# A change to a kernel

A Trainium2 kernel in Tile. Each change is traced through the code before it is run; then its result is given, and at the end why.

## The inputs

From the reference program:

~~~python
D_MODEL = 1024
BATCH = 1
SEQ = 256
DEPTH = 2
CHUNK = 64
Q_BLOCK = 128
N_MEM = 256
EPS = 1e-6
NEG_INF = -1e30
ROPE_THETA = 500000.0
RET_THETA = 10000.0
RET_HEADS = 4
RET_DK = 64
RET_DV = 128
MLA_HEADS = 8
MLA_Q_RANK = 256
MLA_KV_RANK = 128
MLA_NOPE = 64
MLA_ROPE = 32
MLA_DV = 64
DIFF_HEADS = 4
DIFF_HD = 64
DIFF_ROT = DIFF_HD // 4
N_BRANCH = 3
BRANCH_WIDTH = 512
CROSS_HEADS = 4
CROSS_HD = D_MODEL // CROSS_HEADS
D_FF = 2816
IN_SPLITS = (
    RET_HEADS * RET_DK,
    RET_HEADS * RET_DK,
    RET_HEADS * RET_DV,
    RET_HEADS * RET_DV,
    MLA_Q_RANK,
    MLA_KV_RANK + MLA_ROPE,
    2 * DIFF_HEADS * DIFF_HD,
    2 * DIFF_HEADS * DIFF_HD,
    2 * DIFF_HEADS * DIFF_HD,
    N_BRANCH * D_MODEL,
)
IN_WIDTH = sum(IN_SPLITS)
kernel_name = 'hybrid_streaming_encoder_block'
_drawn_inputs = setup_inputs
def setup_inputs(seed: int = 0) -> dict:
    key = jax.random.key(seed)
    ks = jax.random.split(key, 24)
    f32 = jnp.float32
    def dense(k, shape, fan_in):
        return jax.random.normal(k, shape, f32) * (fan_in ** -0.5)
    def gains(k, shape):
        return 1.0 + 0.05 * jax.random.normal(k, shape, f32)
    offsets = jax.random.randint(ks[2], (BATCH, 1), 0, 64) * CHUNK
    positions = (offsets + jnp.arange(SEQ)[None, :]).astype(jnp.int32)
    return {
        'x': jax.random.normal(ks[0], (BATCH, SEQ, D_MODEL), f32),
        'mem': jax.random.normal(ks[1], (BATCH, N_MEM, D_MODEL), f32),
        'positions': positions,
        'ffn1_norms': gains(ks[3], (DEPTH, 2, D_MODEL)),
        'ffn1_w13': dense(ks[4], (DEPTH, D_MODEL, 2 * D_FF), D_MODEL),
        'ffn1_w2': dense(ks[5], (DEPTH, D_FF, D_MODEL), D_FF),
        'mix_norms': gains(ks[6], (DEPTH, 2, D_MODEL)),
        'w_in': dense(ks[7], (DEPTH, D_MODEL, IN_WIDTH), D_MODEL),
        'mla_q_norm': gains(ks[8], (DEPTH, MLA_Q_RANK)),
        'mla_kv_norm': gains(ks[9], (DEPTH, MLA_KV_RANK)),
        'mla_wq_b': dense(ks[10], (DEPTH, MLA_Q_RANK, MLA_HEADS * (MLA_NOPE + MLA_ROPE)), MLA_Q_RANK),
        'mla_wkv_b': dense(ks[11], (DEPTH, MLA_KV_RANK, MLA_HEADS * (MLA_NOPE + MLA_DV)), MLA_KV_RANK),
        'diff_lambda': 0.1 * jax.random.normal(ks[12], (DEPTH, 4, DIFF_HD), f32),
        'w_branch': dense(ks[13], (DEPTH, N_BRANCH, BRANCH_WIDTH, D_MODEL), BRANCH_WIDTH),
        'w_out': dense(ks[14], (DEPTH, D_MODEL, D_MODEL), D_MODEL),
        'cross_norms': gains(ks[15], (DEPTH, 3, D_MODEL)),
        'cross_wq': dense(ks[16], (DEPTH, D_MODEL, D_MODEL), D_MODEL),
        'cross_wkv': dense(ks[17], (DEPTH, D_MODEL, 2 * D_MODEL), D_MODEL),
        'cross_wo': dense(ks[18], (DEPTH, D_MODEL, D_MODEL), D_MODEL),
        'ffn2_norms': gains(ks[19], (DEPTH, 2, D_MODEL)),
        'ffn2_w13': dense(ks[20], (DEPTH, D_MODEL, 2 * D_FF), D_MODEL),
        'ffn2_w2': dense(ks[21], (DEPTH, D_FF, D_MODEL), D_FF),
    }
def setup_inputs(seed=0):
    import zlib
    import numpy as np
    out = dict(_drawn_inputs(seed))
    spreads = {}
    factors = {'mla_q_norm': 8.0, 'mla_kv_norm': 3.642, 'diff_lambda': 5.254}
    for name, (base, spread) in spreads.items():
        noise = np.random.default_rng([zlib.crc32(name.encode()), seed]).standard_normal(out[name].shape)
        drawn = base * np.exp(spread * noise) if base else spread * noise
        out[name] = __import__('jax').numpy.asarray(drawn.astype(out[name].dtype))
    for name, factor in factors.items():
        out[name] = (out[name] * factor).astype(out[name].dtype)
    return out
~~~

## The kernel

This version passes the check below. Parts that the changes do not touch are left out, as marked.

~~~python
import math
from contextlib import ExitStack
from itertools import chain
import numpy as np
import concourse.bass as bass
import concourse.tile as tile
from concourse import mybir
from concourse._compat import with_exitstack
F32 = mybir.dt.float32
F32R = mybir.dt.float32r
BF16 = mybir.dt.bfloat16
I32 = mybir.dt.int32
# ... lines 13 to 15 left out
PSUM = bass.MemoryType.PSUM
P = 128
D = 1024
KD = D // P
SEQ = 256
NT = SEQ // P
DEPTH = 2
D_FF = 2816
EPS = 1e-6
NEG = -2.0 ** 100
# ... lines 26 to 30 left out
RET_H, MLA_H, DIFF_H, X_H = 4, 8, 4, 4
C_RQK, C_RV, C_RG = 0, 512, 1024
C_MLA, C_DQ, C_DK, C_DV, C_GATE = 1536, 1952, 2464, 2976, 3488
W_MLA = 416
ROPE_W = 112
LAMBDA_INIT = [0.8 - 0.6 * math.exp(-0.3 * l) for l in range(DEPTH)]
def _kn(name, idx, k0, nk, cols):
    return (name, idx, k0, nk, cols)
def _chunk(name, idx, cols):
    return [_kn(name, idx, k, 2, cols) for k in range(0, KD, 2)]
def _ffn_blocks(f, l):
    w13, w2 = f"{f}_w13", f"{f}_w2"
    out = {("w13", 0): _chunk(w13, (l,), [(2560, 2816), (D_FF + 2560, D_FF + 2816)]), ("w2", 0): [_kn(w2, (l,), k, 1, [(0, D)]) for k in (20, 21)]}
    for c in range(1, 6):
        o = (c - 1) * 512
        out["g", c] = _chunk(w13, (l,), [(o, o + 512)])
# ... lines 47 to 52 stand in the diff
    n = w.shape[-1]
    return w.reshape(-1, 4, 32, n).transpose(0, 2, 1, 3).reshape(-1, n)
def _lay(inputs, blk):
    name, idx, k0, nk, cols = blk
    w = inputs[name][idx]
    if name in ("ffn1_w2", "ffn2_w2") or name == "w_branch" and idx[1] < 2:
        w = _turned(w)
    parts = [w[k0 * P:(k0 + nk) * P, a:b].reshape(nk, P, b - a) for a, b in cols]
    a = np.concatenate(parts, axis=2) if len(parts) > 1 else parts[0]
    return np.ascontiguousarray(a.transpose(1, 0, 2)).reshape(-1)
def _blk_width(blk):
    return blk[3] * sum(b - a for a, b in blk[4])
class Stream:
    def __init__(self):
        self.blocks = []
        self.off = {}
        self.size = 0
    def place(self, blk):
        if blk not in self.off:
            self.off[blk] = self.size
            self.blocks.append(blk)
            self.size += P * _blk_width(blk)
        return self.off[blk]
def _freeze(blk):
    name, idx, k0, nk, cols = blk
    return (name, idx, k0, nk, tuple(cols))
@with_exitstack
def hybrid_encoder(ctx: ExitStack, tc: tile.TileContext, stream: Stream, t: dict, out: bass.AP):
    nc = tc.nc
    ws = t["ws"]
    const = ctx.enter_context(tc.tile_pool(name="const", bufs=1))
# ... lines 84 to 86 left out
    wk = ctx.enter_context(tc.tile_pool(name="wk", bufs=2))
    st = ctx.enter_context(tc.tile_pool(name="st", bufs=48))
    xp = ctx.enter_context(tc.tile_pool(name="xp", bufs=1))
    dram = ctx.enter_context(tc.tile_pool(name="dram", bufs=4, space=bass.MemoryType.DRAM))
    pps = ctx.enter_context(tc.tile_pool(name="pps", bufs=8, space=PSUM))
    def ps_tile():
        return pps.tile([P, 512], F32, tag="ps", name="ps")
    def stat(n=1):
        return st.tile([P, n], F32, tag="st", name="st", padded_shape=[P, 8])
    x = [xp.tile([P, D], F32, name=f"x{i}") for i in range(NT)]
    ident = const.tile([P, P], F32, name="ident")
    gain0 = stat(KD)
# ... lines 99 to 101 left out
    nc.scalar.activation(stat(), mhalf[:, :1], AF.Silu)
    zero = wk.tile([P, 512], F32R, tag="t", name="zero")
    nc.vector.memset(zero.bitcast(F32), 0.0)
    idle = ps_tile()
    for _ in range(14):
        nc.tensor.matmul(idle, lhsT=zero[:, :P], rhs=zero, start=True, stop=True)
    def gain_tile(ap, n=D):
# ... lines 109 to 111 left out
    def rsq(ss, n=1, eps=EPS, c=1.0):
        a, b = stat(n), stat(n)
        nc.gpsimd.tensor_scalar(out=a, in0=ss, scalar1=eps, scalar2=c, op0=ALU.add, op1=ALU.mult)
        nc.gpsimd.tensor_tensor(out=b, in0=a, in1=mhalf[:, :n], op=ALU.pow)
        return b
    def mean_sq(src, n):
        ss = stat()
        junk = wk.tile([P, D], BF16, tag="junk", name="junk", bufs=1)
        nc.scalar.activation(junk[:, :n], src, AF.Square, scale=1.0 / math.sqrt(n), accum_out=ss)
        return ss
    def split(h, l, src, scale=None):
        if scale is None:
            nc.scalar.activation(h, src, AF.Copy)
            nc.vector.tensor_tensor(out=l, in0=src, in1=h.bitcast(F32), op=ALU.subtract)
        else:
            nc.scalar.activation(h, src, AF.Copy, scale=scale)
            nc.vector.scalar_tensor_tensor(out=l, in0=src, scalar=scale, in1=h.bitcast(F32), op0=ALU.mult, op1=ALU.subtract)
    def load(blk, parts=1):
        blk = _freeze(blk)
        w = _blk_width(blk)
        off = stream.place(blk)
        raw = wp.tile([P, w], F32, tag="raw", name="raw", padded_shape=[P, BLK])
        h = hp.tile([P, w], F32R, tag="wh", name="wh", padded_shape=[P, BLK])
        l = hp.tile([P, w], F32R, tag="wl", name="wl", padded_shape=[P, BLK])
        for n in range(parts):
            c = slice(n * w // parts, (n + 1) * w // parts)
            nc.sync.dma_start(out=raw[:, c], in_=ws[off:off + P * w].rearrange("(p e) -> p e", p=P)[:, c])
            split(h[:, c], l[:, c], raw[:, c])
        nk = blk[3]
        return (h.rearrange("p (k n) -> p k n", k=nk), l.rearrange("p (k n) -> p k n", k=nk))
    queue = []
    def defer(fn, pieces=1):
        queue.append(fn if pieces == 1 else lambda: defer(fn, pieces - 1))
# ... lines 145 to 156 left out
        for _ in gen:
# ... lines 158 to 168 left out
    def mm3(o, ah, al, bh, bl, first, last):
        mm2(o, ah, bh, bl, first)
        nc.tensor.matmul(o, lhsT=al, rhs=bh, start=False, stop=last)
    def gemm_chunk(o, aT, blocks, j0=0, total=None, low_last=False):
        tiles = [(bh[:, k, :], bl[:, k, :]) for bh, bl in blocks for k in range(bh.shape[1])]
        total = total or len(tiles)
        for k, (bh, bl) in enumerate(tiles):
# ... lines 176 to 180 left out
        for k, (bh, bl) in enumerate(tiles if low_last else []):
# ... lines 182 to 197 left out
        o, tiles, r = [ps_tile() for _ in range(NT)], [], []
# ... lines 199 to 234 left out
    def gemm_rows(o, n, aT, j, blk, first, last):
        bh, bl = blk
        c = slice(n * 512, n * 512 + 512)
        mm3(o, aT[0][:, j, :], aT[1][:, j, :], bh[:, 0, c], bl[:, 0, c], first, last)
    def transposes(src, n, rows=P):
        p = ps_tile()
        for i in range(n):
            nc.tensor.transpose(p[:rows, i * P:(i + 1) * P], src[:, i * rows:(i + 1) * rows], ident)
        return p
    def two(pool, tag, k):
        return [tuple(pool.tile([P, k, P], F32R, tag=f"{tag}{part}{i}", name=f"{tag}{part}{i}") for part in "hl") for i in range(NT)]
    xT = two(xp, "xT", KD)
    def into_T(dst, j0, src, nblk, scale=None):
        p = transposes(src, nblk)
        pv = p[:, :nblk * P].rearrange("p (k t) -> p k t", k=nblk)
        split(dst[0][:, j0:j0 + nblk, :], dst[1][:, j0:j0 + nblk, :], pv, scale)
    def turn(src, nk, use, c=4, halves=1, by=nc.gpsimd):
# ... lines 252 to 268 left out
    def into(dst, part=slow_split):
# ... lines 270 to 277 left out
    def boundary(i, y, pg, ng, c):
        parts, tt = [], []
        def half(h):
            cc = slice(h * 512, h * 512 + 512)
            parts.append(stat())
            junk = wk.tile([P, D], BF16, tag="junk", name="junk", bufs=1)
            nc.scalar.activation(junk[:, :512], y[h], AF.Square, scale=math.sqrt(c / D), accum_out=parts[h])
            tt.append(wk.tile([P, 512], F32, tag="t", name="t"))
# ... lines 286 to 333 left out
    def ffn(f, l, r, pg, ng, beside=lambda: None):
        b = _ffn_blocks(f, l)
        with tc.tile_pool(name="ff", bufs=2) as ff:
# ... lines 337 to 354 left out
            if first:
                with tc.tile_pool(name="first", bufs=1) as pool:
# ... lines 357 to 360 left out
            for c in range(1, 6):
                if c > 1 or first:
                    blocks = [load(k) for k in b["g", c]]
                    for i in range(NT):
                        gate[c, i] = ps_tile()
                        gemm_chunk(gate[c, i], xT[i], blocks)
                blocks = [load(k) for k in b["u", c]]
                for i in range(NT):
                    o = ps_tile()
                    gemm_chunk(o, xT[i], blocks)
                    gated(i, c, gate[c, i], o, r[i])
                if c < 5:
                    for n, k in enumerate(b["w2", c - 1]):
                        blk = load(k)
# ... lines 375 to 381 left out
            for c in (4, 5):
                aT = [gT[c, i] for i in range(NT)]
                work += [(aT, n, k) for n, k in enumerate(b["w2", c])]
            return finish(accs, work, pg, ng, 4.0)
    cs = const.tile([P, NT, 2, ROPE_W], F32, name="cs")
    def rope_tables():
        with tc.tile_pool(name="rt", bufs=1) as rt:
# ... lines 389 to 399 left out
            k, k1, k0 = (rt.tile([P, NT * n], F32, name=f"k{j}") for j in range(3))
            rest, parts = 2 * math.pi, []
            lows = [2 * math.pi, 2.4492935982947064e-16]
            for _ in range(4):
                e = math.floor(math.log2(rest))
                c = math.floor(rest / 2.0 ** (e - 11)) * 2.0 ** (e - 11)
                parts.append(c)
                rest -= c
            parts.append(rest + lows[1])
            def round_to(dst, src, bits, scale=1.0):
                m = 1.5 * 2.0 ** (23 + bits)
                if scale != 1.0:
                    nc.vector.tensor_scalar(out=dst, in0=src, scalar1=scale, scalar2=None, op0=ALU.mult)
                    src = dst
                nc.vector.tensor_scalar(out=dst, in0=src, scalar1=m, scalar2=None, op0=ALU.add)
                nc.vector.tensor_scalar(out=dst, in0=dst, scalar1=m, scalar2=None, op0=ALU.subtract)
            def take(digit, cs_):
                for c in cs_:
                    nc.vector.scalar_tensor_tensor(out=a, in0=digit, scalar=-c, in1=a, op0=ALU.mult, op1=ALU.add)
            for digits in ((22, 11, 0), (0,)):
                round_to(k, a, 0, 1.0 / (2 * math.pi)) if len(digits) == 1 else nc.vector.tensor_scalar(
                    out=k, in0=a, scalar1=1.0 / (2 * math.pi), scalar2=None, op0=ALU.mult)
                for bits in digits:
                    if len(digits) == 1:
                        take(k, parts[:4])
# ... lines 425 to 427 left out
                    take(k1, parts)
# ... lines 429 to 432 left out
            nc.scalar.activation(hs, ang, AF.Sin, scale=0.5)
            nc.vector.tensor_tensor(out=hs, in0=hs, in1=hs, op=ALU.mult)
            nc.vector.tensor_scalar(out=hs, in0=hs, scalar1=-2.0, scalar2=1.0, op0=ALU.mult, op1=ALU.add)
            o = 0
            for w in (32, 16, 8):
                s = slice(o, o + w)
                d0, d1 = slice(2 * o, 2 * o + w), slice(2 * o + w, 2 * o + 2 * w)
                nc.vector.tensor_copy(out=cs[:, :, 0, d0], in_=hs[:, :, s])
                nc.vector.tensor_copy(out=cs[:, :, 0, d1], in_=hs[:, :, s])
                nc.vector.tensor_scalar(out=cs[:, :, 1, d0], in0=sn[:, :, s], scalar1=-1.0, scalar2=None, op0=ALU.mult)
                nc.vector.tensor_copy(out=cs[:, :, 1, d1], in_=sn[:, :, s])
                o += w
    hidden = const.tile([64, 64], F32, name="hidden")
    nc.vector.memset(hidden, NEG)
    def softmax_parts(pool, parts, w, bufs=E_BUFS):
        n = sum(s.shape[1] for s in parts)
        nm, sums = stat(n), stat(n)
        e = pool.tile([P, n, 256], F32, tag="e", name="e", bufs=bufs)
        h = 0
        for s in parts:
            m = s.shape[1]
            nc.vector.tensor_reduce(out=nm[:, h:h + m], in_=s, axis=AX.X, op=ALU.max, negate=True)
            for j in range(m):
# ... lines 456 to 461 stand in the diff
        return parts, [parts[h // m][:, h % m, :] for h in range(n)]
    def mixer(l, r, pg, ng):
        with ExitStack() as es:
            mp = es.enter_context(tc.tile_pool(name="mp", bufs=2))
            m1 = es.enter_context(tc.tile_pool(name="m1", bufs=1))
            li = LAMBDA_INIT[l]
# ... lines 468 to 473 stand in the diff
                nc.scalar.activation(dst, src, AF.Copy, scale=scale)
            def project(a, b, use):
                blocks = [load(k) for k in _chunk("w_in", (l,), [(a, b)])]
                for i in range(NT):
                    o = ps_tile()
                    gemm_chunk(o[:, :b - a], xT[i], blocks)
                    use(i, o)
                    yield
            def transpose_to(dst, src, rows=P):
                def go():
                    p = transposes(src, 4, rows)
                    evac(dst, p[:rows].rearrange("p (h t) -> p h t", h=4))
                defer(go)
            def turn_to(dst, src, c, halves):
                turn(src, 4, lambda m: nc.gpsimd.tensor_copy(out=dst.rearrange("p h (a t) -> p a h t", a=4), in_=m), c, halves)
            def run(*gens):
                for g in gens:
                    for _ in g:
                        pass
            def rope(dst, src, tab):
                h, d = src.shape[1], src.shape[2]
                a, b = (big(f"tmp{j}")[:, :h * d].rearrange("p (h d) -> p h d", h=h) for j in "ab")
                half = d // 2
                bc = lambda s, w: s.unsqueeze(1).to_broadcast([P, h, w])
# ... lines 498 to 505 stand in the diff
                    nc.gpsimd.tensor_scalar(out=c[i], in0=r[i], scalar1=s, scalar2=None, op0=ALU.mult)
                r2.append(stat())
                nc.gpsimd.tensor_tensor(out=r2[i], in0=r[i], in1=r[i], op=ALU.mult)
                csr.append(m1.tile([P, 2, ROPE_W], F32, name=f"csr{i}"))
# ... lines 510 to 516 stand in the diff
            def gate(b, n):
                pair = mp.tile([P, NT, 512], F32, tag="e", name="tg", bufs=E_BUFS)
                def use(i, o):
                    tg[b, n, i] = pair[:, i, :]
                    nc.scalar.activation(tg[b, n, i], o, AF.Tanh, scale=rh[i])
                c0 = C_GATE + b * D + n * 512
                yield from project(c0, c0 + 512, use)
            def branch(b, n, y):
                blocks = [load(_kn("w_branch", (l, b), k, 2, [(n * 512, n * 512 + 512)])) for k in (0, 2)]
                for i in range(NT):
                    o = ps_tile()
                    gemm_chunk(o, y[i], blocks)
                    g = tg[b, n, i]
                    if b == 0:
                        z[i, n] = m1.tile([P, 512], F32, tag=f"z{i}{n}", name="z")
                        nc.vector.scalar_tensor_tensor(out=z[i, n], in0=g, scalar=1.0, in1=o, op0=ALU.add, op1=ALU.mult)
                    else:
                        nc.vector.scalar_tensor_tensor(out=g, in0=g, scalar=1.0, in1=o, op0=ALU.add, op1=ALU.mult)
                        nc.vector.tensor_tensor(out=z[i, n], in0=z[i, n], in1=g, op=ALU.add)
                    if b == 2:
                        defer(lambda i=i, n=n: into_T(xT[i], 4 * n, z[i, n], 4, scale=0.5), 2)
                yield
# ... lines 539 to 542 left out
            def new_yT():
                return [tuple(mp.tile([P, 4, P], F32R, tag=f"yT{i}{part}", name=f"yT{i}{part}") for part in "hl") for i in range(NT)]
            def head_norm(o, n, w, pre_sq=None, c=1.0):
                sq = big("rot")
                nc.scalar.activation(sq, o, AF.Square)
                ss = stat(n)
                nc.vector.tensor_reduce(out=ss, in_=sq.rearrange("p (h d) -> p h d", h=n), axis=AX.X, op=ALU.add)
                if pre_sq is not None:
                    s1, ss = ss, stat(n)
                    nc.gpsimd.tensor_tensor(out=ss, in0=s1, in1=pre_sq, op=ALU.mult)
                a = stat(n)
                nc.gpsimd.tensor_scalar(out=a, in0=ss, scalar1=1.0 / w, scalar2=None, op0=ALU.mult)
                return rsq(a, n, c=c)
            rT = m1.tile([P, 4, SEQ], F32, tag="kd", name="rT")
            rv = [m1.tile([P, 512], F32, tag=f"v{i}", name=f"rv{i}") for i in range(NT)]
            rg = [m1.tile([P, 512], F32, tag=f"qd{i}", name=f"rg{i}") for i in range(NT)]
            def use_rqk(i, o):
                rot = big("rot")
                rope(heads(rot, 64), heads(o, 64), csr[i][:, :, :64])
                transpose_to(rT[:, :, i * P:(i + 1) * P], rot)
            def use_rg(i, o):
# ... lines 564 to 587 stand in the diff
            dqT = [m1.tile([P, DIFF_H, P], F32, tag=f"qd{i}", name=f"dqT{i}") for i in range(NT)]
            dkT = m1.tile([P, DIFF_H, SEQ], F32, tag="kd", name="dkT")
            dv = [m1.tile([P, 512], F32, tag=f"v{i}", name=f"dv{i}") for i in range(NT)]
            def use_dqk(which):
                def use(i, o):
                    rot = big("rot")
                    evac(rot, o, r[i] if which else r8[i])
                    rope(heads(rot, 64)[:, :, :16], heads(o, 64)[:, :, :16], csr[i][:, :, 96:] if which else csd[i])
                    turn_to(dkT[:, :, i * P:(i + 1) * P] if which else dqT[i], rot, 2, 2)
                return use
            y_ret, y_mla = new_yT(), new_yT()
            def retention():
                oo = [ps_tile() for _ in range(NT)]
                sd = {}
                def scores(h):
                    if h % 2:
                        return
                    pair = [ps_tile() for _ in range(2)]
                    for k in range(NT):
                        for e, s in enumerate(pair):
# ... lines 608 to 610 left out
                    for e, s in enumerate(pair):
                        dec = big("tmpb")[:, :384]
                        nc.sync.dma_start(out=dec, in_=t["c_decay"][:, h + e, :])
                        sd[h + e] = big("tmpa")[:, :384]
                        nc.vector.tensor_tensor(out=sd[h + e], in0=s[:, :384], in1=dec, op=ALU.mult)
                def values(h):
                    c = slice(h * P, (h + 1) * P)
                    nc.tensor.matmul(oo[0][:, c], lhsT=sd[h][:, :P], rhs=rv[0][:, c], start=True, stop=True)
                    nc.tensor.matmul(oo[1][:, c], lhsT=sd[h][:, P:256], rhs=rv[0][:, c], start=True, stop=False)
                    nc.tensor.matmul(oo[1][:, c], lhsT=sd[h][:, 256:], rhs=rv[1][:, c], start=False, stop=True)
                yield from skew([[lambda h=h: scores(h), lambda h=h: values(h)] for h in range(RET_H)])
                for i in range(NT):
                    f = head_norm(oo[i], RET_H, 128)
                    f2 = stat(RET_H)
                    nc.gpsimd.tensor_scalar(out=f2, in0=f, scalar1=rh[i], scalar2=None, op0=ALU.mult)
                    yi = big("rot")
                    nc.vector.tensor_tensor(out=yi, in0=oo[i], in1=rg[i], op=ALU.mult)
# ... lines 628 to 667 stand in the diff
                         project(C_DV, C_DV + 512, lambda i, o: evac(dv[i], o, r[i])),
                         branches(0, y_ret), gates(1), branches(1, y_mla), gates(2))
            weave(pairs(expand()), retention(), fill=fill)
            def latent():
                steps = []
                for i in range(NT):
                    c = {}
                    steps += [[lambda i=i, c=c, g=g, fn=fn: fn(i, c, g) for fn in (scores, probs, values)] for g in range(2)]
                    steps[-1].append(lambda i=i, c=c: turn(c["y"], 4, into(y_mla[i])))
# ... lines 677 to 685 stand in the diff
                    c["rs"] = stat(MLA_H)
                    c["op"] = ps_tile()
                nc.vector.reciprocal(out=c["rs"][:, 4 * g:4 * g + 4], in_=c["sums", g])
                c["pT", g] = mp.tile([P, NT, 512], F32, tag="pT", name="pT", bufs=1)
                for k in range(i + 1):
                    p = ps_tile()
                    for h in range(4):
                        nc.tensor.transpose(p[:, h * P:(h + 1) * P], c["e", g][:, h, k * P:(k + 1) * P], ident)
                    nc.vector.tensor_copy(out=c["pT", g][:, k, :], in_=p)
            def values(i, c, g):
                op = c["op"]
                for h in range(4):
                    cc = slice((4 * g + h) * 64, (4 * g + h) * 64 + 64)
                    for k in range(i + 1):
                        nc.tensor.matmul(op[:, cc], lhsT=c["pT", g][:, k, h * P:(h + 1) * P], rhs=mv[k][:, 4 * g + h, :], start=k == 0, stop=k == i)
                if g == 1:
                    c["y"] = big("rot")
                    nc.vector.tensor_tensor(out=heads(c["y"], 64), in0=heads(op, 64), in1=c["rs"].unsqueeze(2).to_broadcast([P, MLA_H, 64]), op=ALU.mult)
            weave(latent(), fill=fill)
            lp = heads(big("rot")[:, :256], 64)
# ... lines 706 to 708 left out
            ls, le, nlam = stat(2), stat(2), m1.tile([P, 1], F32, name="nlam")
            nc.vector.tensor_reduce(out=ls, in_=lpv[:, :, 0, :], axis=AX.X, op=ALU.add)
# ... lines 711 to 714 left out
            def differential():
                steps = []
                for i in range(NT):
                    c = {}
                    steps += [[lambda i=i, c=c, g=g, fn=fn: fn(i, c, g) for fn in (dscores, dprobs, dvalues)] for g in range(2)]
                    steps[-1].append(lambda i=i, c=c: into_T(y_diff[i], 0, c["y"], 4))
                yield from skew(steps)
            def dscores(i, c, g):
                w = P * (i + 1)
                parts = [ps_tile()[:, :2 * w].rearrange("p (h w) -> p h w", h=2) for _ in range(2)]
                for h in range(2):
# ... lines 726 to 734 stand in the diff
                c["e", g] = e, sums = softmax_parts(mp, parts, w)
                rs, cf = stat(4), stat(2)
                nc.vector.reciprocal(out=rs, in_=sums)
                nc.gpsimd.tensor_copy(out=c["r1"][:, 2 * g:2 * g + 2], in_=rs[:, :2])
                nc.vector.scalar_tensor_tensor(out=cf, in0=sums[:, :2], scalar=nlam, in1=rs[:, 2:], op0=ALU.mult, op1=ALU.mult)
                for h in range(2):
                    nc.vector.scalar_tensor_tensor(out=e[:, h, :w], in0=e[:, 2 + h, :w], scalar=cf[:, h:h + 1], in1=e[:, h, :w], op0=ALU.mult, op1=ALU.add)
            def dprobs(i, c, g):
                e = c["e", g][0]
                p = ps_tile()
                pv = p.rearrange("p (k h t) -> p k h t", k=2, h=2)
                for h in range(2):
                    for k in range(i + 1):
                        nc.tensor.transpose(pv[:, k, h, :], e[:, h, k * P:(k + 1) * P], ident)
                c["pT", g] = pT = mp.tile([P, 512], F32, tag="pT", name="pT", bufs=1, padded_shape=[P, D])
                nc.vector.tensor_copy(out=pT[:, :(i + 1) * 256], in_=p[:, :(i + 1) * 256])
            def dvalues(i, c, g):
                op = c["op"]
                pTv = c["pT", g].rearrange("p (k h t) -> p k h t", k=2, h=2)
                for h in range(2):
                    cc = slice((2 * g + h) * P, (2 * g + h + 1) * P)
                    for k in range(i + 1):
                        nc.tensor.matmul(op[:, cc], lhsT=pTv[:, k, h, :], rhs=dv[k][:, cc], start=k == 0, stop=k == i)
                if g == 1:
                    q1, f2 = stat(DIFF_H), stat(DIFF_H)
# ... lines 760 to 762 left out
                    c["y"] = big("rot")
                    nc.vector.tensor_tensor(out=heads(c["y"], P), in0=heads(op, P), in1=f2.unsqueeze(2).to_broadcast([P, DIFF_H, P]), op=ALU.mult)
            mem = [xp.tile([P, KD, SEQ], F32R, tag=f"big{n}", name="mem") for n in range(2)]
            weave(differential(), fill=fill)
            weave(chain(fill, branches(2, y_diff)), memory(l, mem))
            work = [(xT, n, k) for n, k in enumerate(_rows("w_out", (l,), 8))]
            return finish(new_accs(), work, pg, ng, 1.0, True), mem
    def memory(l, mem):
        g = wp.tile([P, D], F32, tag="raw", name="mgain")
        nc.sync.dma_start(out=g, in_=t["cross_norms"][l, 2].partition_broadcast(P))
        for i in range(NT):
            m = wp.tile([P, D], F32, tag="raw", name="m")
            nc.sync.dma_start(out=m, in_=t["mem"][i * P:(i + 1) * P, :])
            rm = rsq(mean_sq(m, D))
            nc.vector.scalar_tensor_tensor(out=m, in0=m, scalar=rm, in1=g, op0=ALU.mult, op1=ALU.mult)
            c = slice(i * P, (i + 1) * P)
            yield
            for h in range(2):
                into_T((mem[0][:, :, c], mem[1][:, :, c]), 4 * h, m[:, h * 512:h * 512 + 512], 4)
            yield
    def cross(l, r, mem, pg, ng):
        with ExitStack() as es:
            cp = es.enter_context(tc.tile_pool(name="cp", bufs=2))
            c1 = es.enter_context(tc.tile_pool(name="c1", bufs=1))
            mh, ml = mem
            kT = [c1.tile([P, KD, SEQ], F32R, name=f"xkT{part}") for part in "hl"]
            def to_T(dst, j0, i, o, scale=1.0, soon=False):
                qs = cp.tile([P, 512], F32, tag="qs", name="qs")
                tiles = [d[:, j0:j0 + 4, i * P:(i + 1) * P] for d in dst]
                if soon:
                    nc.scalar.activation(qs.rearrange("p (k j c) -> p k c j", k=4, c=4), o.rearrange("p (k c j) -> p k c j", k=4, c=4), AF.Copy, scale=scale)
                    defer(lambda: into_T(tiles, 0, qs, 4))
                else:
                    nc.scalar.activation(qs, o, AF.Copy, scale=scale)
                    turn(qs, 4, into(tiles))
            def of_memory(col, use):
                for n in range(2):
                    c0 = col + n * 512
                    blocks = [load(k) for k in _chunk("cross_wkv", (l,), [(c0, c0 + 512)])]
                    for i in range(NT):
                        o = ps_tile()
                        gemm_chunk(o, (mh[:, :, i * P:(i + 1) * P], ml[:, :, i * P:(i + 1) * P]), blocks)
                        use(n, i, o)
                        yield
            for _ in of_memory(0, lambda n, i, o: to_T(kT, 4 * n, i, o)):
                pass
            qT = [c1.tile([P, KD, SEQ], F32R, name=f"xqT{part}") for part in "hl"]
            r16 = []
            for i in range(NT):
                r16.append(stat())
                nc.gpsimd.tensor_scalar(out=r16[i], in0=r[i], scalar1=1.0 / 16, scalar2=None, op0=ALU.mult)
            for n in range(2):
                blocks = [load(k) for k in _chunk("cross_wq", (l,), [(n * 512, n * 512 + 512)])]
                for i in range(NT):
                    o = ps_tile()
                    gemm_chunk(o, xT[i], blocks)
                    to_T(qT, 4 * n, i, o, r16[i], True)
            v = [[c1.tile([P, D], F32R, name=f"xv{part}{i}") for part in "hl"] for i in range(NT)]
            pT = [c1.tile([P, NT, X_H, SEQ], F32R, name=f"xpT{part}") for part in "hl"]
            es_ = {}
            def scores(i):
                parts, s = score_tiles(X_H, 256)
                for h in range(X_H):
                    for d in range(2):
                        j, c = 2 * h + d, slice(i * P, (i + 1) * P)
                        mm3(s[h], qT[0][:, j, c], qT[1][:, j, c], kT[0][:, j, :], kT[1][:, j, :], d == 0, d == 1)
                es_[i], sums = softmax_parts(cp, parts, 256, 2)
                rs = stat(X_H)
# ... lines 831 to 833 left out
            def probs(i):
                for k in range(NT):
                    p = ps_tile()
                    for h in range(X_H):
                        nc.tensor.transpose(p[:, h * P:(h + 1) * P], es_[i][:, h, k * P:(k + 1) * P], ident)
                    split(*(d[:, k, :, i * P:(i + 1) * P] for d in pT), p.rearrange("p (h t) -> p h t", h=X_H))
            fill = of_memory(D, lambda n, i, o: split(*(d[:, n * 512:n * 512 + 512] for d in v[i]), o))
            next(fill)
            weave(skew([[lambda i=i: scores(i), lambda i=i: probs(i)] for i in range(NT)]), fill)
            for h in range(X_H):
                p = ps_tile().rearrange("p (d t) -> p d t", d=2)
                for d in range(2):
                    c = slice((2 * h + d) * P, (2 * h + d + 1) * P)
                    for k in range(NT):
                        mm3(p[:, d, :], v[k][0][:, c], v[k][1][:, c], pT[0][:, k, h, :], pT[1][:, k, h, :], k == 0, k == 1)
                for i in range(NT):
                    split(*(d[:, 2 * h:2 * h + 2, :] for d in xT[i]), p[:, :, i * P:(i + 1) * P])
            work = [(xT, n, k) for n, k in enumerate(_rows("cross_wo", (l,), 8))]
# ... lines 852 to 859 left out
def _constants():
    inv = []
    for dim, theta in ((64, 10000.0), (32, 500000.0), (16, 500000.0)):
        e = np.arange(0, dim, 2, dtype=np.float32) / np.float32(dim)
        inv.append(np.float32(1) / (theta ** e.astype(np.float64)).astype(np.float32))
    lg = np.log(np.float32(1.0) - np.float32(2.0) ** (np.float32(-5.0) - np.arange(RET_H, dtype=np.float32)))
    m, n = np.arange(P)[:, None], np.arange(SEQ)[None, :]
    decay = np.zeros((P, RET_H, 384), np.float32)
    for h in range(RET_H):
# ... lines 869 to 885 stand in the diff
def kernel(**inputs):
    import concourse.bacc as _bacc
    from concourse.bass_utils import run_bass_kernel_spmd as _run
    inputs = {k: np.asarray(v) for k, v in inputs.items()}
    nc = _bacc.Bacc("TRN2", target_bir_lowering=False, num_devices=1, dynamic_dma_scratch_size=1024)
    arrays = {"x": inputs["x"][0], "mem": inputs["mem"][0]}
    for name in _SMALL:
        arrays[name] = inputs[name][0] if name == "positions" else inputs[name]
    arrays["gain0"] = inputs["ffn1_norms"][0, 0].reshape(KD, P).T
    arrays["xT"] = arrays["x"].reshape(NT, P, KD, P).transpose(3, 0, 2, 1)
    arrays |= _constants()
    args = {}
    for name, a in arrays.items():
        arrays[name] = a = np.ascontiguousarray(a)
        args[name] = nc.dram_tensor(f"in_{name}", a.shape, mybir.dt.from_np(a.dtype), kind="ExternalInput").ap()
    args["ws"] = nc.dram_tensor("in_ws", (WS_SIZE,), F32, kind="ExternalInput").ap()
    out = nc.dram_tensor("out_0_dram", (SEQ, D), F32, kind="ExternalOutput").ap()
# ... lines 903 to 905 left out
    ws = np.empty(WS_SIZE, np.float32)
    for blk in stream.blocks:
# ... lines 908 to 913 left out
    return np.asarray(r.results[0]["out_0_dram"]).reshape(1, SEQ, D)
~~~

## The check

Each version is built for the chip and then run in the instruction-level simulator with its race detector on. The run must end, and the outputs must be finite and agree with the reference within bounds. A version can fail by a data race, a semaphore race, a deadlock, NaN or inf, wrong values, a read of memory that it has not written, or a refusal by the build. The simulator fills memory that was never written with NaN and refuses most reads of bytes that still belong to an earlier tile. Tile gives a tile its slot at its first write; tiles of one tag take their slots in the order in which the code first writes them, while other ready work may be reordered; a deadlock over slots is found when the kernel is built.

## Change 1, to the kernel above

~~~diff
--- before.py
+++ after.py
@@ -47,6 +47,9 @@
         out["u", c] = _chunk(w13, (l,), [(D_FF + o, D_FF + o + 512)])
         out["w2", c] = [_kn(w2, (l,), 4 * (c - 1) + k, 1, [(0, D)]) for k in range(4)]
     return out
+BLOCK_HEADS = [4 * g + h + e for g in range(2) for h in range(2) for e in (0, 2)]
+def _per_head(d, a, b, order):
+    return [(h * d + a, h * d + b) for h in order]
 def _rows(name, idx, nk):
     return [_kn(name, idx, k, 1, [(0, D)]) for k in range(nk)]
 def _turned(w):
@@ -456,6 +459,10 @@
                 nc.scalar.activation(e[:, h, :w], s[:, j, :], AF.Exp, bias=nm[:, h:h + 1], accum_out=sums[:, h:h + 1])
                 h += 1
         return e, sums
+    def mask(parts, w):
+        for part in parts:
+            late = part[:64, :, w - 64:]
+            nc.vector.tensor_tensor(out=late, in0=late, in1=hidden.unsqueeze(1).to_broadcast([64, 2, 64]), op=ALU.add)
     def score_tiles(n, w):
         m = n if n * w <= 512 else 2
         parts = [ps_tile()[:, :m * w].rearrange("p (h w) -> p h w", h=m) for _ in range(n // m)]
@@ -468,6 +475,7 @@
             gq = m1.tile([P, 384], F32, name="gq")
             nc.sync.dma_start(out=gq[:, :256], in_=t["mla_q_norm"][l].partition_broadcast(P))
             nc.sync.dma_start(out=gq[:, 256:], in_=t["mla_kv_norm"][l].partition_broadcast(P))
+            nc.scalar.activation(gq[:, :256], gq[:, :256], AF.Copy, scale=96.0 ** -0.5)
             def big(tag):
                 return mp.tile([P, 512], F32, tag=tag, name=tag, bufs=4 if tag == "rot" else 2)
             def evac(dst, src, scale=1.0):
@@ -498,8 +506,10 @@
                 nc.vector.tensor_tensor(out=a, in0=src, in1=bc(tab[:, 0, :], d), op=ALU.mult)
                 nc.vector.tensor_tensor(out=b[:, :, :half], in0=src[:, :, half:], in1=bc(tab[:, 1, :half], half), op=ALU.mult)
                 nc.vector.tensor_tensor(out=b[:, :, half:], in0=src[:, :, :half], in1=bc(tab[:, 1, half:], half), op=ALU.mult)
+                if dst.shape[1] > h:
+                    a, b = (s.to_broadcast([P, dst.shape[1], d]) for s in (a, b))
                 nc.vector.tensor_tensor(out=dst, in0=a, in1=b, op=ALU.add)
-            csr, csd, csq, r2, r8, rh = [], [], [], [], [], []
+            csr, csd, r2, r8, rh = [], [], [], [], []
             for i in range(NT):
                 for c, s in ((r8, 0.125), (rh, 0.5)):
                     c.append(stat())
@@ -510,7 +520,6 @@
                 nc.gpsimd.tensor_scalar(out=csr[i], in0=cs[:, i], scalar1=r[i], scalar2=None, op0=ALU.mult)
                 csd.append(m1.tile([P, 2, 16], F32, name=f"csd{i}"))
                 nc.gpsimd.tensor_scalar(out=csd[i], in0=cs[:, i, :, 96:], scalar1=r8[i], scalar2=None, op0=ALU.mult)
-                csq.append(m1.tile([P, 2, 32], F32, name=f"csq{i}"))
             def heads(ap, d):
                 return ap.rearrange("p (h d) -> p h d", d=d)
             z, tg = {}, {}
@@ -564,24 +573,31 @@
                 th = big("rot")
                 nc.scalar.activation(th, o, AF.Tanh, scale=rh[i])
                 nc.vector.scalar_tensor_tensor(out=rg[i], in0=th, scalar=1.0, in1=o, op0=ALU.add, op1=ALU.mult)
-            cT = [tuple(m1.tile([P, 3, P], F32R, tag=f"z{i}{n}", name="cT", padded_shape=[P, 4, P]) for n in range(2)) for i in range(NT)]
-            fq, fkv, kr = [], [], []
+            cq, cl, ckv = (m1.tile([P, 2, SEQ], F32R, tag=f"z{n}", name="cT") for n in ("00", "01", "10"))
+            cTh, cTl = [cq[:, 0, :], cq[:, 1, :], ckv[:, 0, :]], [cl[:, 0, :], cl[:, 1, :], ckv[:, 1, :]]
+            lat = [xp.tile([P, KD, SEQ], F32, tag=f"big{n}", name="lat") for n in range(2)]
+            qnT, knT, qrT, krT = lat[0][:, :4, :], lat[1][:, :4, :], lat[0][:, 4:6, :], lat[0][:, 6, :]
             def use_mla(i, o):
-                cg = big("rot")[:, :384]
-                nc.vector.tensor_tensor(out=cg, in0=o[:, :384], in1=gq, op=ALU.mult)
-                defer(lambda: into_T(cT[i], 0, cg, 3))
-                kr.append(m1.tile([P, 1, 32], F32, name=f"kr{i}"))
-                rope(kr[i], o[:, 384:W_MLA].unsqueeze(1), csr[i][:, :, 64:96])
-                for a, n, f, c in ((0, 256, fq, 96.0), (256, 128, fkv, 1.0)):
-                    ss = stat()
+                tok = slice(i * P, (i + 1) * P)
+                cg = big("rot")
+                rope(heads(cg[:, 384:], 32), o[:, 384:W_MLA].unsqueeze(1), csr[i][:, :, 64:96])
+                ss, f = stat(2), stat(2)
+                ranges = ((0, 256), (256, 384))
+                for n, (a, b) in enumerate(ranges):
                     junk = wk.tile([P, D], BF16, tag="junk", name="junk", bufs=1)
-                    nc.scalar.activation(junk[:, :n], o[:, a:a + n], AF.Square, accum_out=ss)
-                    a1 = stat()
-                    nc.gpsimd.tensor_scalar(out=a1, in0=ss, scalar1=r2[i], scalar2=1.0 / n, op0=ALU.mult, op1=ALU.mult)
-                    pw = rsq(a1, c=c)
-                    f.append(stat())
-                    nc.gpsimd.tensor_tensor(out=f[i], in0=pw, in1=r[i], op=ALU.mult)
-                nc.gpsimd.tensor_scalar(out=csq[i], in0=cs[:, i, :, 64:96], scalar1=fq[i], scalar2=None, op0=ALU.mult)
+                    nc.scalar.activation(junk[:, a:b], o[:, a:b], AF.Square, scale=(b - a) ** -0.5, accum_out=ss[:, n:n + 1])
+                ms = stat(2)
+                nc.gpsimd.tensor_scalar(out=ms, in0=ss, scalar1=r2[i], scalar2=None, op0=ALU.mult)
+                pw = rsq(ms, 2)
+                nc.gpsimd.tensor_scalar(out=f, in0=pw, scalar1=r[i], scalar2=None, op0=ALU.mult)
+                for n, (a, b) in enumerate(ranges):
+                    nc.vector.scalar_tensor_tensor(out=cg[:, a:b], in0=o[:, a:b], scalar=f[:, n:n + 1], in1=gq[:, a:b], op0=ALU.mult, op1=ALU.mult)
+                def go():
+                    p = heads(transposes(cg, 4), P)
+                    split(cq[:, :, tok], cl[:, :, tok], p[:, :2, :])
+                    split(cTh[2][:, tok], cTl[2][:, tok], p[:, 2, :])
+                    evac(krT[:, tok], p[:, 3, :])
+                defer(go)
             lead(_chunk("w_in", (l,), [(C_RV, C_RV + 512)]), lambda i, o: evac(rv[i], o, r[i]),
                  _chunk("w_in", (l,), [(C_RQK, C_RQK + 512)]), use_rqk)
             run(project(C_MLA, C_MLA + W_MLA, use_mla))
@@ -628,40 +644,45 @@
                     nc.vector.tensor_tensor(out=heads(yi, P), in0=heads(yi, P), in1=f2.unsqueeze(2).to_broadcast([P, RET_H, P]), op=ALU.mult)
                     turn(yi, 4, into(y_ret[i]))
                     yield
-            qk = [xp.tile([P, MLA_H, SEQ], F32, tag=f"big{n}", name="qk") for n in range(2)]
-            qT = [qk[0][:98, :, i * P:(i + 1) * P] for i in range(NT)]
-            kT = qk[1][:98]
-            for i in range(NT):
-                nc.sync.dma_start(out=qk[0][96:98, :, i * P:(i + 1) * P], in_=t["c_qmask"][:, i])
-            nc.sync.dma_start(out=qk[1][96:98], in_=t["c_kmask"])
             mv = [m1.tile([P, MLA_H, 64], F32, name=f"mv{i}") for i in range(NT)]
             def expand():
-                bq = [load(_kn("mla_wq_b", (l,), k, 1, [(0, 768)])) for k in range(2)]
-                for i in range(NT):
-                    for g in range(2):
-                        o = ps_tile()[:, :384]
-                        for k in range(2):
-                            c = slice(g * 384, g * 384 + 384)
-                            mm3(o, cT[i][0][:, k, :], cT[i][1][:, k, :], bq[k][0][:, 0, c], bq[k][1][:, 0, c], k == 0, k == 1)
-                        ov = heads(o, 96)
-                        qc = heads(big("rot")[:, :384], 96)
-                        evac(qc[:, :, :64], ov[:, :, :64], fq[i])
-                        rope(qc[:, :, 64:], ov[:, :, 64:], csq[i])
-                        transpose_to(qT[i][:96, 4 * g:4 * g + 4, :], qc.rearrange("p h d -> p (h d)"), 96)
+                every = range(MLA_H)
+                bq = [load(_kn("mla_wq_b", (l,), k, 1, _per_head(96, 0, 64, BLOCK_HEADS) + _per_head(96, 64, 96, every))) for k in range(2)]
+                bkv = load(_kn("mla_wkv_b", (l,), 0, 1, _per_head(P, 0, 64, BLOCK_HEADS) + _per_head(P, 64, P, every)))
+                def rotated(i):
+                    tok = slice(i * P, (i + 1) * P)
+                    o = ps_tile()[:, :256]
+                    for k in range(2):
+                        mm3(o, cTh[k][:, tok], cTl[k][:, tok], bq[k][0][:, 0, 512:], bq[k][1][:, 0, 512:], k == 0, k == 1)
+                    rot = big("rot")
+                    rope(heads(rot[:, :256], 32), heads(o, 32), cs[:, i, :, 64:96])
+                    def go():
+                        evac(qrT[:, :, tok], heads(transposes(rot, 2)[:, :256], P))
+                    defer(go)
+                def value(i):
+                    tok = slice(i * P, (i + 1) * P)
+                    o = ps_tile()
+                    mm3(o, cTh[2][:, tok], cTl[2][:, tok], bkv[0][:, 0, 512:], bkv[1][:, 0, 512:], True, True)
+                    evac(mv[i], heads(o, 64))
+                def blocks(dst, n, w, k0):
+                    o = heads(ps_tile(), SEQ)
+                    for m in range(2):
+                        c = slice((2 * n + m) * P, (2 * n + m + 1) * P)
+                        for k, (h, lo) in enumerate(w):
+                            mm3(o[:, m, :], h[:, 0, c], lo[:, 0, c], cTh[k0 + k], cTl[k0 + k], k == 0, k == len(w) - 1)
+                    evac(dst[:, 2 * n:2 * n + 2, :], o)
+                rotated(0)
+                yield
+                value(0)
+                yield
+                for dst, w, k0 in ((qnT, bq, 0), (knT, [bkv], 2)):
+                    for n in range(2):
+                        blocks(dst, n, w, k0)
                         yield
-                bh, bl = load(_kn("mla_wkv_b", (l,), 0, 1, [(0, D)]))
-                for i in range(NT):
-                    for g in range(2):
-                        o = ps_tile()
-                        c = slice(g * 512, g * 512 + 512)
-                        mm3(o, cT[i][0][:, 2, :], cT[i][1][:, 2, :], bh[:, 0, c], bl[:, 0, c], True, True)
-                        ov = heads(o, P)
-                        qc = heads(big("rot")[:, :384], 96)
-                        evac(qc[:, :, :64], ov[:, :, :64], fkv[i])
-                        nc.gpsimd.tensor_copy(out=qc[:, :, 64:], in_=kr[i].to_broadcast([P, 4, 32]))
-                        evac(mv[i][:, 4 * g:4 * g + 4, :], ov[:, :, 64:], fkv[i])
-                        transpose_to(kT[:96, 4 * g:4 * g + 4, i * P:(i + 1) * P], qc.rearrange("p h d -> p (h d)"), 96)
-                        yield
+                rotated(1)
+                yield
+                value(1)
+                yield
             fill = chain(project(C_RG, C_RG + 512, use_rg), gates(0),
                          project(C_DQ, C_DQ + 512, use_dqk(0)),
                          project(C_DK, C_DK + 512, use_dqk(1)),
@@ -677,9 +698,17 @@
                 yield from skew(steps)
             def scores(i, c, g):
                 w = P * (i + 1)
-                parts, s = score_tiles(4, w)
-                for h in range(4):
-                    nc.tensor.matmul(s[h], lhsT=qT[i][:, 4 * g + h, :], rhs=kT[:, 4 * g + h, :w], start=True, stop=True)
+                tok = slice(i * P, (i + 1) * P)
+                parts = [ps_tile()[:, :2 * w].rearrange("p (h w) -> p h w", h=2) for _ in range(2)]
+                for h in range(2):
+                    for j in range(2):
+                        rows = slice(64 * j, 64 * j + 64)
+                        nc.tensor.matmul(parts[j][:, h, :], lhsT=qnT[rows, 2 * g + h, tok], rhs=knT[rows, 2 * g + h, :w], start=h == 0, stop=False)
+                for h in range(2):
+                    for j in range(2):
+                        rows = slice(64 * j + 32 * h, 64 * j + 32 * h + 32)
+                        nc.tensor.matmul(parts[j][:, h, :], lhsT=qrT[rows, g, tok], rhs=krT[rows, :w], start=False, stop=h == 1)
+                mask(parts, w)
                 c["e", g], c["sums", g] = softmax_parts(mp, parts, w)
             def probs(i, c, g):
                 if g == 0:
@@ -726,9 +755,7 @@
                     for j in range(2):
                         b0 = 64 * j
                         nc.tensor.matmul(parts[j][:, h, :], lhsT=dqT[i][b0:b0 + 64, 2 * g + h, :], rhs=dkT[b0:b0 + 64, 2 * g + h, :w], start=True, stop=True)
-                for part in parts:
-                    late = part[:64, :, w - 64:]
-                    nc.vector.tensor_tensor(out=late, in0=late, in1=hidden.unsqueeze(1).to_broadcast([64, 2, 64]), op=ALU.add)
+                mask(parts, w)
                 if g == 0:
                     c["r1"] = stat(DIFF_H)
                     c["op"] = ps_tile()
@@ -869,17 +896,10 @@
         d = np.where(m // 64 <= n // 64, np.exp(float(lg[h]) * np.abs(n - m)), 0.0) * 0.125
         decay[:, h, :256] = d
         decay[:, h, 256:] = d[:, :P]
-    qmask = np.zeros((2, NT, MLA_H, P), np.float32)
-    kmask = np.zeros((2, MLA_H, SEQ), np.float32)
-    for i in range(NT):
-        qmask[i, i, :, :64] = 1.0
-        kmask[i, :, i * P + 64:(i + 1) * P] = NEG
     return {
         "c_ident": np.eye(P, dtype=np.float32),
         "c_inv": np.concatenate(inv).astype(np.float32),
         "c_decay": decay,
-        "c_qmask": qmask,
-        "c_kmask": kmask,
     }
 _SMALL = ["positions", "ffn1_norms", "mix_norms", "mla_q_norm", "mla_kv_norm", "diff_lambda", "cross_norms", "ffn2_norms"]
 WS_SIZE = 2 * (2 * 3 * D * D_FF + D * 6560 + 256 * 768 + P * D + 3 * 512 * D + 5 * D * D)
~~~

### Trace

1. Hunks in order.
- `BLOCK_HEADS`, `_per_head`: host-side column orders for `mla_wq_b` and `mla_wkv_b`.
- `mask`: the DVE add of `hidden` on PSUM, now shared by `scores` and `dscores`.
- `gq[:, :256]` scaled in place on ScalarE by 96^-0.5.
- `rope`: broadcast when `dst` has more heads than `src`; `csq` removed.
- `use_mla`: `cq`, `cl`, `ckv` on tags `z00`, `z01`, `z10`; `lat` on `big0`, `big1`, now declared earlier; `cg` is the full 512 columns; a deferred `go` writes `cq`, `cl`, `ckv`, `krT`.
- `qk`, `qT`, `kT` and the mask DMAs removed; `expand` rewritten as `rotated`, `value`, `blocks`.
- `scores`: two PSUM tiles, four 64-row matmuls, four 32-row matmuls, `mask`.
- `c_qmask`, `c_kmask` removed.

2. Head order. `BLOCK_HEADS` runs g, h, e: [0,2,1,3,4,6,5,7]. Block b = 2g+h of 128 columns holds heads 4g+h (rows 0:64) and 4g+h+2 (rows 64:128). In `scores`, `parts[j][:, h]` uses rows 64j, so head 4g+h+2j. `softmax_parts` numbers it 2j+h, which is what `probs` and `mv[k][:, 4 * g + h, :]` expect. Rope part: q columns 512:768 are in natural order, 32 per head; `transposes(rot, 2)` puts head 4g+m on rows 32m of block g; `64 * j + 32 * h` = 32(2j+h). The indices agree. Widths: 8·64+8·32 = 768 and 8·64+8·64 = 1024, unchanged, so `WS_SIZE` holds.

3. Scaling. `Square` with scale (b−a)^-0.5 gives the mean square; `ms` = ss·r², `pw` = (ms+eps)^-0.5, `f` = pw·r. Before, c = 96 gave 96^-0.5 inside `fq`; it now sits in `gq[:, :256]`, which feeds both q parts. `rotated` therefore uses the unscaled `cs[:, i, :, 64:96]`, and `evac(mv[i], ...)` has no scale since `fkv` is inside `cg[:, 256:384]`. The key rope uses `csr` (carrying r), as `kr` did. The arithmetic is equivalent.

4. Is all of `cg` written before `transposes(cg, 4)`? `rope` writes 384:512 as 4 heads of 32; `a`, `b` are [P,1,32], broadcast to [P,4,32]. The two `scalar_tensor_tensor` write 0:256 and 256:384, each with one PSUM input `o`. All 512 columns are covered, and `krT` holds four copies of the key rope on rows 0, 32, 64, 96.

5. Tags. `cq` is 2·256·4 = 2048 B per partition, the size of `z[i, n]` (512·4). Last readers are `value(1)` and `blocks`, inside `expand`. `z` is first written in `branches(0, y_ret)`, after seven generators of `fill`; `y_ret` itself comes from `retention`, woven with `expand`. `weave` and `pairs` are left out. `cT` sat on the same tags with its last read also at the end of `expand`, and no instruction of `expand` reads `z`. For `lat[0]`: the first write moves up to the `go` of `use_mla` (`krT`). The earlier holder of `big0` in layer 1 is `mem` of layer 0, released in `cross`, before this mixer. `mem` of this layer is written in `memory`, after `latent`. `lat[0][:, 7]` and `lat[1][:, 4:]` are never read. No slot cycle shows in the printed lines.

6. Are deferred writes traced before their readers? `blocks` reads `cTh[k]` over all 256 tokens, so it needs `go` for i = 1; `scores(1)` needs `qrT[:, :, 128:256]` from the last `rotated`. The draining of `queue` is left out. Loads and matmuls of `rotated(0)`, `value(0)` precede `blocks`, and `value(1)` follows `rotated(1)`; the point cannot be closed from the printed lines.

7. `blocks` accumulation. `o` is [P,2,256] in one bank. m = 0: k = 0 starts, k = 1 stops; then m = 1 starts. The Trainium skill, "PSUM — Partial Sum Buffer", says a first matmul clears the written-bits of the whole bank on the quadrants written but leaves data. Group 0 is complete by then, so its columns 0:256 survive.

8. `scores` flags, i = 1, w = 256, tile `parts[0]`: h = 0 with `start=True` clears the bank on all 128 partitions, writes columns 0:256. h = 1 with `start=False` finds bits clear on 256:512 and overwrites. The two rope matmuls find bits set and add. For i = 0 the columns are 0:128 and 128:256, likewise. One start per bank with disjoint columns gives the right sums, provided the writes do not collide.

9. PE row tiles into one bank. Issue order for any i, g:
1: bank A, rows 0:64; 2: bank B, rows 64:128; 3: A, 0:64; 4: B, 64:128;
5: A, rows 0:32; 6: B, rows 64:96; 7: A, rows 32:64; 8: B, rows 96:128.
All outputs span 128 partitions. Are 5 and 7 apart in time? They are both 32-row tiles, at row groups 0 and 1, and both write bank A; 6 and 8 are row groups 2 and 3 and both write bank B. The Trainium skill, "TensorE: Matmul & The Clock Gate", states that matmuls on distinct row groups run concurrently, starting about 4 ns apart, and that four row tiles go to as many banks. So 5, 6, 7, 8 can all be in the array together; 6 lying between 5 and 7 does not separate them, because it occupies another row group. The Trainium skill, "PSUM — Partial Sum Buffer", states that different row tiles may not access one bank at the same time, that software must synchronize them, and that a different address in the same bank and quadrant still collides. Is there a wait? Tile gives two TensorE instructions queue order only, and 5 and 7 write disjoint columns (0:w, w:2w) with nothing on another engine between them. Their operands `qrT`, `krT` are the same for all four, so no wait on data falls between 5 and 7. In `dscores` and in matmuls 1 to 4 each bank is fed from one row tile only (`64 * j` for both h); the term `32 * h` is what breaks that pairing. The collision stands, first at `scores(0, c, 0)` of layer 0.

10. Operand legality. `lhsT` and `rhs` start on the same partition in each matmul: 0, 32, 64, 96, positions the tile rule lists. Whether the builder accepts a start at 96 is not in the printed lines. `qnT`, `knT`, `qrT`, `krT` are F32 on both sides; `mm3` in `blocks` has F32R on both sides with N = 256.

11. `mask`. `hidden` [64,64] is added on partitions 0:64, columns w−64:w, two heads per part: queries of the first chunk lose the keys of the second, the same region `qmask[i, i, :, :64]` × `kmask` covered. NEG is finite, and each row keeps at least 64 open keys, so the sums stay positive. The removed DMAs fed only the mask rows 96:98 of `qk`, which is removed too.

12. Weighing. Indices, scales, accumulation flags and coverage close. The collision of step 9 follows from printed lines on every call of `scores`, with no wait between the two writes. A build refusal of the row-96 operand would come earlier but is unsupported by the printed code; the deferred-write order of step 6 is open. The forecast is a PSUM bank conflict between the 32-row rope matmuls.

Verdict before the run: it fails with a data race (chance of passing: 27 in 100).

### Result

The version failed with a data race.

~~~text
PsumBankConflict: PSUM bank conflict (core 0): PE WRITE(ps_2674) and the earlier PE WRITE(ps_2674) both use PSUM bank 3, partitions 0-31, and nothing orders them: the earlier instruction is PE instruction #1281 and engine PE is only synchronized with PE instructions through #1204. PSUM collision: two Tensor Engine matmuls from different row tiles (stationary operands at SBUF partitions 0 and 32, tiling mode 32x128) write the same PSUM bank quadrant (partitions 0-127 and 0-127) without ordering. The PE array runs different row tiles of one tiling mode concurrently; on trn2 this is NRT error 1004 (PSUM_COLLISION) at 4 or more fp32 columns per matmul and silently wrong sums at 1-2 columns.
Prior Instruction I-2680 :  PE Matmult out=[dt.float32@ps_2674_set:[[512, 128], [1, 128]]] in=[dt.float32@lat_1730_set+1536:[[2048, 32], [1, 128]], dt.float32@lat_1730_set+1024:[[2048, 32], [1, 128]]] start_tensor_calc=False stop_tensor_calc=False tile_size=(32, 128) tile_position=(0, 0) 
Current Instruction I-2682 :  PE Matmult out=[dt.float32@ps_2674_set+128:[[512, 128], [1, 128]]] in=[dt.float32@lat_1730_set+67072:[[2048, 32], [1, 128]], dt.float32@lat_1730_set+66560:[[2048, 32], [1, 128]]] start_tensor_calc=False stop_tensor_calc=True tile_size=(32, 128) tile_position=(32, 0)  update:S[PE_49]+=7
~~~

## Trying a fix

Step 9 already found this: the prior write at `tile_position=(0, 0)` and the current one at `(32, 0)` are its matmuls 5 and 7. I-2680 and I-2682 write columns 0:128 and 128:256 of `ps_2674`, bank 3. The repair gives both heads of a bank one 64-row tile.

~~~diff
--- before.py
+++ after.py
@@ -577,5 +577,6 @@
             cTh, cTl = [cq[:, 0, :], cq[:, 1, :], ckv[:, 0, :]], [cl[:, 0, :], cl[:, 1, :], ckv[:, 1, :]]
             lat = [xp.tile([P, KD, SEQ], F32, tag=f"big{n}", name="lat") for n in range(2)]
-            qnT, knT, qrT, krT = lat[0][:, :4, :], lat[1][:, :4, :], lat[0][:, 4:6, :], lat[0][:, 6, :]
+            qnT, knT, qrT, krT = lat[0][:, :4, :], lat[1][:, :4, :], lat[0][:, 4:6, :], lat[0][:, 6:8, :]
+            nc.vector.memset(krT, 0.0)
             def use_mla(i, o):
                 tok = slice(i * P, (i + 1) * P)
@@ -597,5 +598,7 @@
                     split(cq[:, :, tok], cl[:, :, tok], p[:, :2, :])
                     split(cTh[2][:, tok], cTl[2][:, tok], p[:, 2, :])
-                    evac(krT[:, tok], p[:, 3, :])
+                    for m in range(4):
+                        rows = slice(32 * m, 32 * m + 32)
+                        evac(krT[rows, m % 2, tok], p[rows, 3, :])
                 defer(go)
             lead(_chunk("w_in", (l,), [(C_RV, C_RV + 512)]), lambda i, o: evac(rv[i], o, r[i]),
@@ -707,6 +710,6 @@
                 for h in range(2):
                     for j in range(2):
-                        rows = slice(64 * j + 32 * h, 64 * j + 32 * h + 32)
-                        nc.tensor.matmul(parts[j][:, h, :], lhsT=qrT[rows, g, tok], rhs=krT[rows, :w], start=False, stop=h == 1)
+                        rows = slice(64 * j, 64 * j + 64)
+                        nc.tensor.matmul(parts[j][:, h, :], lhsT=qrT[rows, g, tok], rhs=krT[rows, h, :w], start=False, stop=h == 1)
                 mask(parts, w)
                 c["e", g], c["sums", g] = softmax_parts(mp, parts, w)
~~~

Each bank now receives all four matmuls from row tile 64j, so queue order suffices. Slice h of `krT` holds keys on head 2j+h's 32 rows and zeros on its neighbour's, which leaves the sums unchanged. Slice 7 of `lat[0]` was unused, so no space is added. The memset moves the first write on `big0` slightly earlier, after the last layer's readers. The open drain of `queue` and unseen numerical bounds remain the main risks. Chance of passing: 80 in 100.

The patched version passed the check.

The run confirms that the patched version builds, ends without a race and agrees with the reference; it was not run on a chip. The patch cures the fault: the zero rows in `krT` let each bank's rope matmuls share the row tile of its `qnT` matmuls. It gives up the four separate 32-row tiles, half of each rope contraction now being zeros, and adds a memset and three more `evac` calls per `go`. `dscores` needs no mending.

## Why change 1 failed

The deciding rule is in the Trainium skill, "PSUM — Partial Sum Buffer": different row tiles must not write one bank at once, disjoint columns do not help, and software must order them. Before the change, `scores` issued one matmul per head on `qT[i]` and `kT`, both cut `[:98]` from partition 0, so all of them shared one tile position. That page reports error 1004 on trn2 from four fp32 columns per matmul, and the 32-row matmuls write at least 128, so a chip can be expected to raise that error (not run there).

The trace in hindsight. Step 9 decided it. Step 5 has two false details that did not bear on the verdict: five generators, not seven, are listed before `branches(0, y_ret)` in `fill`, and the last reader of `cq` and `cl` is `rotated(1)`, which comes after `blocks`. The first result settles the doubt of step 10: the build accepted the operands starting at partition 96. Steps 5 and 6 rested on left-out lines (`weave`, `pairs`, the draining of `queue`). Step 5's slot question is settled, as the build found no cycle. The patched version's pass closes step 6 as well: `go` and the last `rotated` keep their places there, and the outputs agreed. The sums of step 8 were unchecked when the first run stopped; the same pass bears out its flags, which the patch left alone. The second pair, 6 and 8 on bank B, was not reached by the first run, and the patched line removes it too.

To carry over. When a change splits a contraction into matmuls on partition slices of `lhsT` and `rhs`, list the start partition and the PSUM tile of each one. Two different row tiles of one tiling mode writing the same bank on a shared 32-partition quadrant need separate PSUM tiles, a wait or an explicit drain, even at disjoint columns and with another matmul issued between them; otherwise give both writes one row tile, with zeros on the rows that must not count.
